# A change to a kernel

A Trainium2 kernel in raw Bass. Each change is traced through the code before it is run; then its result is given, and at the end why.

## The inputs

From the reference program:

~~~python
D_MODEL = 1024
BATCH = 1
SEQ = 512
DEPTH = 1
N_META = 16
BLOCK_Q = 128
A_HEADS = 8
A_HEAD_DIM = 64
A_WIDTH = A_HEADS * A_HEAD_DIM
IDX_HEADS = 8
IDX_DIM = 64
TOPK_MAX = 256
B_HEADS = 8
B_NOPE = 64
B_ROPE = 32
B_V = 64
B_WIDTH = B_HEADS * B_V
Q_LORA = 256
KV_LORA = 128
ROPE_THETA = 10000.0
REL_BUCKETS = 32
REL_MAX_DIST = 128
D_MIX = A_WIDTH + B_WIDTH
IN_SPLITS = (
    A_WIDTH,
    A_WIDTH,
    A_WIDTH,
    A_WIDTH,
    IDX_HEADS * IDX_DIM,
    IDX_DIM,
    IDX_HEADS,
    Q_LORA,
    KV_LORA,
    B_ROPE,
    B_WIDTH,
)
D_IN = sum(IN_SPLITS)
IN_OFFSETS = tuple(int(v) for v in np.cumsum(IN_SPLITS)[:-1])
ALPHA = (2.0 * DEPTH) ** 0.25
BETA = (8.0 * DEPTH) ** -0.25
LN_EPS = 1e-5
RMS_EPS = 1e-6
NEG = float(np.finfo(np.float32).min)
kernel_name = "hymba_dsa_mla_deepnorm"
_drawn_inputs = setup_inputs
def setup_inputs(seed: int = 0) -> dict:
    key = jax.random.key(seed)
    ks = jax.random.split(key, 16)
    f32 = jnp.float32
    nrm = lambda k, shape: jax.random.normal(k, shape, dtype=f32)
    return {
        "x": nrm(ks[0], (BATCH, SEQ, D_MODEL)),
        "meta_tokens": nrm(ks[1], (N_META, D_MODEL)),
        "ln_emb_g": 1.0 + 0.02 * nrm(ks[2], (D_MODEL,)),
        "ln_emb_b": 0.02 * nrm(ks[3], (D_MODEL,)),
        "w_in": nrm(ks[4], (DEPTH, D_MODEL, D_IN)) * D_MODEL ** -0.5,
        "w_uq": nrm(ks[5], (DEPTH, Q_LORA, B_HEADS * (B_NOPE + B_ROPE))) * Q_LORA ** -0.5,
        "q_norm_g": 1.0 + 0.02 * nrm(ks[6], (DEPTH, Q_LORA)),
        "w_ukv": nrm(ks[7], (DEPTH, KV_LORA, B_HEADS * (B_NOPE + B_V))) * KV_LORA ** -0.5,
        "kv_norm_g": 1.0 + 0.02 * nrm(ks[8], (DEPTH, KV_LORA)),
        "rel_bias": 0.2 * nrm(ks[9], (REL_BUCKETS, A_HEADS)),
        "w_out": nrm(ks[10], (DEPTH, D_MIX, D_MODEL)) * (D_MIX ** -0.5) * BETA,
        "ln_post_g": 1.0 + 0.02 * nrm(ks[11], (DEPTH, D_MODEL)),
        "ln_post_b": 0.02 * nrm(ks[12], (DEPTH, D_MODEL)),
    }
def setup_inputs(seed=0):
    import zlib
    import numpy as np
    out = dict(_drawn_inputs(seed))
    spreads = {}
    factors = {'ln_emb_g': 2.732,
     'ln_emb_b': 2.824,
     'q_norm_g': 8.0,
     'kv_norm_g': 8.0,
     'rel_bias': 8.0,
     'ln_post_g': 2.829,
     'ln_post_b': 2.887}
    for name, (base, spread) in spreads.items():
        noise = np.random.default_rng([zlib.crc32(name.encode()), seed]).standard_normal(out[name].shape)
        drawn = base * np.exp(spread * noise) if base else spread * noise
        out[name] = __import__('jax').numpy.asarray(drawn.astype(out[name].dtype))
    for name, factor in factors.items():
        out[name] = (out[name] * factor).astype(out[name].dtype)
    return out
~~~

## The kernel

This version passes the check below. Parts that the changes do not touch are left out, as marked.

~~~python
import math
from contextlib import ExitStack
import concourse.bass as bass
import concourse.mybir as mybir
import numpy as np
F32 = mybir.dt.float32
F32R = mybir.dt.float32r
BF16 = mybir.dt.bfloat16
ALU = mybir.AluOpType
ACT = mybir.ActivationFunctionType
AX_X = mybir.AxisListType.X
P = 128
D = 1024
DC = D // P
META = 16
NQ = 512
T = META + NQ
QT = NQ // P
TILES = [(4, META), (0, P), (1, P), (2, P), (3, P)]
CUT = (512, 512, 512, 320)
HIGH_BY_DVE = (2, 4, 6)
HEADS = 8
HD = 64
PAIRS = HEADS // 2
ROPE = 32
QL = 256
KVL = 128
TOPK = 128
PICKED = TOPK - META
ROUNDS = PICKED // 8
BUCKETS = 32
ALPHA = 2.0 ** 0.25
LN_EPS = 1e-5
RMS_EPS = 1e-6
SCALE_A = HD ** -0.5
SCALE_B = (HD + ROPE) ** -0.5
SCALE_W = HEADS ** -0.5
MASKED = -float(2.0 ** 100)
FUTURE = -1e38
TAKEN = -3.4e38
QA, KA, VA, GA, QI, KI, WI, CQ, CKV, KPE, GB = 0, 512, 1024, 1536, 2048, 2560, 2624, 2632, 2888, 3016, 3048
CHUNKS = [(128 * j, min(128, T - 128 * j)) for j in range(5)]
NK = [META + 128 * (i + 1) for i in range(QT)]
POFF = [0, 144, 416, 816]
PW = 1344
SOFF = [800, 0, 1024, 272]
UNITS = [[3, 1, 0], [2]]
CO = [0, 512, 912, 1184, 1328]
IOFF = [896, 1024, 512, 0]
IW = 1280
VECW = 656
RING = 4
RAW = 3
BLOCKS = ([("cq", 0), ("cq", 1), ("ckv", 0), ("kpe", 0), ("ki", 0)] + [("qi", p) for p in range(PAIRS)]
          + [("gate", c) for c in range(DC)] + [("uqpe", 0), ("uv", 0), ("uqk", 1)])
BLOCKS += [("va", 0), ("va", 1), ("va", 2), ("va", 3), ("uqk", 3)]
for _p in range(PAIRS):
    BLOCKS += [("qa", _p), ("ka", _p)]
BLOCKS += [("out", g) for g in range(8)]
WIDE = {("cq", 0), ("ckv", 0), ("va", 0), ("va", 2)}
EXTRA = [("out", 4), ("out", 5)]
NB = {b: n for n, b in enumerate(BLOCKS)}
UP = [(("uv", 0), 4), (("uqk", 1), 0), (("uqk", 1), 3), (("uqk", 3), 0)]
SLOT, PREV = [], []
_pos, _owner = 0, {}
for _b in BLOCKS:
    if _b in WIDE and _pos % 2:
        _pos += 1
    if _b in EXTRA:
        SLOT.append(RING + EXTRA.index(_b))
        PREV.append(None)
        continue
    SLOT.append(_pos % RING)
    PREV.append(_owner.get(_pos % RING))
    _owner[_pos % RING] = len(SLOT) - 1
    _pos += 1
LOW_BY_DVE = [n >= NB["qa", 1] and b not in (("out", 1), ("out", 3)) for n, b in enumerate(BLOCKS)]
def last_reader(b):
    kind, n = BLOCKS[b]
    return {"cq": ("cq", 0, 4), "ckv": ("ckv", 0, 4), "kpe": ("ckv", 0, 4), "ki": ("ki", 0, 1),
            "uqpe": ("qpe", 1, 1), "uv": ("kn", 0, 1), "uqk": ("kn", 2 if n == 1 else 3, 1), "va": ("va", n // 2, 4),
            "ka": ("ka", n, 1), "out": ("out", n, 3)}.get(kind, (kind, n, 0))
def schedule():
    order, loaded = [], [0]
    def need(block, extra=0):
        while loaded[0] < len(BLOCKS) and (loaded[0] <= NB[block] or extra):
            prev = PREV[loaded[0]]
            if (prev is not None and ("J",) + last_reader(prev) not in order
                    or BLOCKS[loaded[0]] in EXTRA and ("S", 2 * HEADS - 1) not in order):
                assert loaded[0] > NB[block], (block, BLOCKS[prev])
                break
            extra -= loaded[0] > NB[block]
            order.append(("W", loaded[0]))
            loaded[0] += 1
    def job(kind, n=0, m=0, extra=1):
        block = {"cq": ("cq", 1), "ckv": ("kpe", 0), "ki": ("ki", 0), "qpe": ("uqpe", 0), "uv": ("uv", 0),
                 "qn": UP[n % PAIRS][0], "kn": UP[n % PAIRS][0], "va": ("va", 2 * n + 1)}.get(kind, (kind, n))
        need(block)
        order.append(("J", kind, n, m))
        need(block, extra)
    for t in range(5):
        job("cq", 0, t)
    for t in range(5):
        job("ckv", 0, t)
    order.append(("RMS",))
    job("ki", 0, 0)
    job("ki", 0, 1)
    job("qi", 0)
    job("qi", 1)
    order.append(("LOW", 0))
    job("gate", 0)
    order.append(("LOW", 1))
    rounds = list(range(ROUNDS))
    for h in range(HEADS):
        order.append(("I", h))
        if h in (2, 4):
            job("gate", h // 2)
        if h in (1, 3):
            job("qi", h // 2 + 2)
        if h % 2:
            order.append(("RES", h // 2))
    for c in range(3, DC):
        job("gate", c)
        order.append(("TOPK", rounds.pop(0)))
        if c % 2:
            order.append(("TOPK", rounds.pop(0)))
    for g in range(2):
        job("qpe", g, 0)
        job("qpe", g, 1)
    order.append(("TOPK", rounds.pop(0)))
    for t in range(5):
        job("uv", 0, t)
    order.append(("ZERO",))
    job("qn", 0)
    job("kn", 0, 0)
    job("kn", 0, 1)
    va = [(g, t) for g in range(2) for t in range(5)]
    outs = [(g, t) for g in range(4) for t in range(QT)]
    for g in range(2 * HEADS):
        p = (g % HEADS) // 2
        more = p + 1 < PAIRS
        if g < HEADS:
            jobs = [("va", *va.pop(0)) for _ in range((2, 1, 1, 1, 2, 1, 2, 0)[g])]
            if g % 2 and more:
                jobs = [("qn", p + 1)] + jobs + [("kn", p + 1, 0), ("kn", p + 1, 1)]
            if g == HEADS - 1:
                jobs = [("qa", 0), ("ka", 0, 0), ("ka", 0, 1)]
        elif more:
            jobs = [("ka", p + 1, 0), ("ka", p + 1, 1)] if g % 2 else [("qa", p + 1)]
        else:
            jobs = [("out", *outs.pop(0)) for _ in range(6)]
        order += [("S", g), ("X", g)]
        values = [("PV", g - 2)] if g >= 2 else []
        if g < HEADS - 1:
            order += [("R", g)]
            if g == 0:
                order.append(("TOPK", rounds.pop(0)))
            if jobs[0][0] == "qn":
                job(*jobs.pop(0), extra=0)
            order += values
        elif not more:
            order += values
            job(*jobs.pop(0), extra=0)
            order += [("R", g)]
        else:
            order += [("R", g)]
        if g == HEADS - 1:
            order.append(("BIAS",))
        for j in jobs:
            job(*j, extra=int(j[0] == "out"))
        if HEADS - 1 <= g and more:
            order += values
        if g:
            order.append(("TP", g - 1))
        need(BLOCKS[0], 2)
        if g < HEADS and rounds:
            order.append(("TOPK", rounds.pop(0)))
        if g == HEADS - 3:
            assert not rounds
            order.append(("MASK",))
        if g == 2 * HEADS - 3:
            order += [("MIX", c) for c in (4, 5, 6, 7)]
        if g == 2 * HEADS - 2:
            order += [("MIX", 0), ("MIX", 1)]
    order += [("PV", 2 * HEADS - 2), ("TP", 2 * HEADS - 1), ("MIX", 2)]
    while outs:
        job("out", *outs.pop(0))
    order.append(("PV", 2 * HEADS - 1))
    need(("out", 5))
    order += [("EARLY", 0), ("EARLY", 1), ("MIX", 3)]
    for t in range(QT):
        job("out", 4, t)
        job("out", 5, t)
        order.append(("LNA", t))
        if t:
            order.append(("LNC", t - 1))
        job("out", 6, t)
        job("out", 7, t)
        order.append(("LNB", t))
    order.append(("LNC", QT - 1))
    return order
ORDER = schedule()
JOBS = [s[1:] for s in ORDER if s[0] == "J"]
NJ = {j: n for n, j in enumerate(JOBS)}
EMPTY = {"cq": (1, 0), "ckv": (1, 0), "ki": (2, 2), "qi": (2, 2), "gate": (1, 0), "qpe": (0, 1), "uv": (1, 0),
         "qn": (1, 1), "kn": (1, 1), "va": (1, 0), "qa": (2, 2), "ka": (4, 4), "out": (0, 1)}
BY_ACT, BY_DVE = [0], [0]
for _j in JOBS:
    BY_ACT.append(BY_ACT[-1] + EMPTY[_j[0]][0])
    BY_DVE.append(BY_DVE[-1] + EMPTY[_j[0]][1])
BLOCK_OF = {"cq": lambda n, m: [("cq", 0), ("cq", 1)], "ckv": lambda n, m: [("ckv", 0), ("kpe", 0)],
            "ki": lambda n, m: [("ki", 0)], "qpe": lambda n, m: [("uqpe", 0)], "uv": lambda n, m: [("uv", 0)],
            "qn": lambda n, m: [UP[n][0]], "kn": lambda n, m: [UP[n][0]],
            "va": lambda n, m: [("va", 2 * n), ("va", 2 * n + 1)]}
MIXED = [s[1] for s in ORDER if s[0] == "MIX"]
LAST_JOB = [NJ[last_reader(_b)] for _b in range(len(BLOCKS))]
LAST_IN_JOB = max(n for n, j in enumerate(JOBS) if j[0] != "out")
TOPK_OPS = 2 * QT
def build(nc, x, meta, ln_emb_g, ln_emb_b, rel_bias, ln_post_g, ln_post_b, weights, gains, onehot, cos_t,
          sin_t, out):
    bias_dram = nc.dram_tensor("bias_by_distance", (HEADS, P, VECW), F32, kind="Internal").ap()
    ctx = ExitStack()
    with ctx:
        def sb(name, shape, dt=F32, into=None):
            return (into or ctx).enter_context(nc.sbuf_tensor(name, shape, dt))
        def sem(name):
            return ctx.enter_context(nc.semaphore(name))
        res = sb("res", [P, QT, D])
        hh = sb("hh", [P, DC, T], F32R)
        hl = sb("hl", [P, DC, T], F32R)
        raw = sb("raw", [P, RAW, DC, P])
        wh = sb("wh", [P, DC, RING * P], F32R)
        wl = sb("wl", [P, DC, RING * P], F32R)
        pr = sb("pr", [P, 2, PW])
        pt = sb("pt", [P, 2, PW])
# ... lines 236 to 290 left out
        ps_s = ctx.enter_context(nc.psum_tensor("ps_s", [P, 1536], F32))
        ps_t = ctx.enter_context(nc.psum_tensor("ps_t", [P, 1024], F32))
        ps_o = ctx.enter_context(nc.psum_tensor("ps_o", [P, 512], F32))
        ps_j = ctx.enter_context(nc.psum_tensor("ps_j", [P, 2, 512], F32))
# ... lines 295 to 326 left out
        job_mm = sem("job_mm")
        job_act = sem("job_act")
        job_dve = sem("job_dve")
        rope_t = sem("rope_t")
# ... lines 331 to 358 left out
        def hbank(c):
            return (ps_s[:, 512:1024], ps_o[:, :], ps_t[:, 512:1024], ps_j[:, 1, :])[c % 4]
        def lbank(k):
            return (ps_s if k % 2 == 0 else ps_t)[:, 0:T]
        def cells(buf, b):
            kind = BLOCKS[b][0]
            rows = {"uv": 7, "uqk": 6 if BLOCKS[b][1] == 1 else 3}.get(kind, DC)
            cols = {"kpe": 72, "ki": HD}.get(kind, P)
            return buf[:, 0:rows, 0:cols]
        def raw_of(b):
            return cells(raw[:, b % RAW, :, :], b)
        def ring_of(high, b):
            buf, slot = (wh if high else wl), SLOT[b]
            if slot >= RING:
                buf, slot = (wxh if high else wxl), slot - RING
            return cells(buf[:, :, slot * P:slot * P + P], b)
        def low_made(eng, b):
            eng.wait_ge(w_low, LOW_BY_DVE[:b + 1].count(False))
            if any(LOW_BY_DVE[:b + 1]):
                eng.wait_ge(w_low_dve, LOW_BY_DVE[:b + 1].count(True))
        def slot_free(eng, b):
            if PREV[b] is not None:
                eng.wait_ge(job_mm, LAST_JOB[PREV[b]] + 1)
            if SLOT[b] >= RING:
                eng.wait_ge(s_neg, 4 * HEADS)
        def low_part(eng, b, done):
            eng.wait_ge(w_high, b + 1)
            slot_free(eng, b)
            eng.tensor_tensor(ring_of(False, b), raw_of(b), ring_of(True, b).bitcast(F32),
                              ALU.subtract).then_inc(done, 1)
        def high_part(act, b):
            act.wait_ge(raw_in[b % RAW], 16 * (b // RAW + 1))
            slot_free(act, b)
            act.activation(ring_of(True, b), raw_of(b), ACT.Copy).then_inc(w_high, 1)
        def q_free(act, kind, n):
            if kind == "qi" and n >= 2:
                act.wait_ge(i_mm, 3 * (2 * n - 2))
            if kind == "qa":
                act.wait_ge(i_mm, 3 * HEADS)
                if n >= 2:
                    act.wait_ge(s_mm, 2 * (HEADS + 2 * n - 2))
        def k_free(act, n):
            if n:
                act.wait_ge(s_mm, 2 * (HEADS + 2 * n))
            else:
                act.wait_ge(s_mm, 2 * HEADS)
                act.wait_ge(job_mm, NJ["kn", PAIRS - 1, 1] + 1)
                act.wait_ge(rope_t, 2)
                act.wait_ge(low_dve, 5)
                act.wait_ge(qpe_in, 32 * PAIRS)
        block = ctx.enter_context(nc.Block())
        @block.sync
        def _(sp):
# ... lines 412 to 416 left out
            sp.dma_start(oh_sb, onehot).then_inc(oh_in, 16)
            for b in range(len(BLOCKS)):
                if b >= RAW:
                    low_made(sp, b - RAW)
# ... lines 421 to 440 left out
        def _(pool):
# ... lines 442 to 455 left out
            for stage, *arg in ORDER:
                if stage == "W":
                    if not LOW_BY_DVE[arg[0]]:
                        low_part(pool, arg[0], w_low)
                elif stage == "RES":
# ... lines 461 to 470 left out
                elif stage == "R":
                    g = arg[0]
                    k = g % 2
                    for n, i in enumerate(UNITS[0] + UNITS[1]):
                        a = pr[:, k, POFF[i]:POFF[i] + NK[i]]
                        if n in (0, 3):
# ... lines 477 to 487 left out
        def _(act):
            def spread_bias(h):
                src = bass.AP(bias_dram.tensor, h * P * VECW, [[VECW - 1, P], [1, T]])
                act.dma_start(bias[:, h, :], src).then_inc(bias_in[h], 16)
# ... lines 492 to 504 left out
            for c in range(DC):
# ... lines 506 to 508 left out
                act.activation(tmp[:, c % 2, :], hbank(c), ACT.Identity, bias=bcol[:, c:c + 1],
                               scale=gcol[:, c:c + 1]).then_inc(h_aff, 1)
                if c not in HIGH_BY_DVE:
                    act.wait_ge(h_aff, c + 1)
                    act.activation(hh[:, c, META:T], tmp[:, c % 2, :], ACT.Copy).then_inc(h_high_act, 1)
# ... lines 514 to 520 left out
            for stage, *arg in ORDER:
# ... lines 522 to 524 left out
                elif stage == "J":
# ... lines 526 to 530 left out
                    if kind == "cq":
                        r = CHUNKS[m][1]
                        act.activation(low[0:r, m, 0:QL], bank[0:r, 0:QL], ACT.Copy).then_inc(job_act, 1)
                    elif kind == "ckv":
                        r = CHUNKS[m][1]
                        act.activation(low[0:r, m, QL:QL + 200], bank[0:r, 0:200], ACT.Copy).then_inc(job_act, 1)
                    elif kind == "ki":
                        for v in range(2):
                            act.activation(ki[HD * v:HD * v + HD, v, 264 * m:264 * m + 264], bank[0:HD, 0:264],
                                           ACT.Copy).then_inc(job_act, 1)
                    elif kind in ("qi", "qa"):
                        q_free(act, kind, n)
                        for e in range(2):
                            act.activation(qs[0:HD, n % 2, e, :], bank[HD * e:HD * e + HD, :], ACT.Copy,
                                           scale=SCALE_A).then_inc(job_act, 1)
                    elif kind == "gate":
                        if n == 0:
                            act.wait_ge(vec_out, 16)
                        act.activation(mix[:, n, :], bank, ACT.Silu).then_inc(job_act, 1)
                    elif kind == "uv":
                        r = CHUNKS[m][1]
                        act.activation(v_b[0:r, m, :], bank[0:r, :], ACT.Copy).then_inc(job_act, 1)
                    elif kind == "qn":
                        act.wait_ge(rope_t, n // 2 + 1)
                        if n:
                            act.wait_ge(s_mm, 4 * n)
                        for e in range(2):
                            r = 32 * ((2 * n + e) % 4)
                            act.dma_start(q_b[HD:HD + 32, e, :], qpe[r:r + 32, n // 2, :]).then_inc(qpe_in, 16)
                        act.activation(q_b[0:HD, 0, :], bank[0:HD, :], ACT.Copy).then_inc(job_act, 1)
                    elif kind == "kn":
                        if n:
                            act.wait_ge(s_mm, 4 * n)
                        act.activation(k_b[0:HD, 0, 264 * m:264 * m + 264], bank[0:HD, 0:264],
                                       ACT.Copy).then_inc(job_act, 1)
                    elif kind == "va":
                        r = CHUNKS[m][1]
                        if n == 0 and m == 0:
                            act.wait_ge(i_mm, 3 * HEADS)
                            act.wait_ge(i_add, 4)
                        act.activation(v_a[0:r, m, 256 * n:256 * n + 256], bank[0:r, 0:256],
                                       ACT.Copy).then_inc(job_act, 1)
                    elif kind == "ka":
                        k_free(act, n)
                        for e in range(2):
                            for v in range(2):
                                act.activation(ks[HD * v:HD * v + HD, e, v, 264 * m:264 * m + 264],
                                               bank[HD * e:HD * e + HD, 0:264], ACT.Copy).then_inc(job_act, 1)
                elif stage == "BIAS":
                    act.wait_ge(vec_out, 16)
# ... lines 581 to 586 left out
                elif stage == "RMS":
                    act.wait_ge(ssq, 10)
                    for k, n in enumerate((QL, KVL)):
                        act.activation(rq[:, k, :], sq[:, k, :], ACT.Sqrt, bias=eps_rms[:, 0:1],
                                       scale=1.0 / n).then_inc(root, 1)
# ... lines 592 to 605 left out
                elif stage == "I":
                    h = arg[0]
                    for u in range(3):
                        act.wait_ge(i_mm, 3 * h + u + 1)
                        if h >= 2:
                            act.wait_ge(i_add, 4 * (h - 1))
                        elif h == 0 and u == 0:
                            act.wait_ge(low_t, 4)
                        w = (512, 512, 256)[u]
                        act.activation(pr[:, h % 2, 512 * u:512 * u + w], ps_s[:, 512 * u:512 * u + w],
                                       ACT.Relu).then_inc(i_relu, 1)
                elif stage == "X":
                    g = arg[0]
                    k = g % 2
                    if HEADS <= g < 2 * HEADS - 1:
                        spread_bias(g - HEADS + 1)
                    for n, i in enumerate(UNITS[0] + UNITS[1]):
                        act.wait_ge(s_neg, 2 * g + (1 if n < 3 else 2))
                        if n == 0 and 2 <= g <= HEADS:
                            act.wait_ge(t_mm, 3 * (g - 1))
                        if n == 0 and g >= 2:
                            act.wait_ge(r_done, 2 * (g - 1))
                        if n == 0 and g < 2:
                            act.wait_ge(i_add, 4 * HEADS)
                        dst = pr[:, k, POFF[i]:POFF[i] + NK[i]]
# ... lines 631 to 660 left out
        def _(dve):
            dve.memset(eps_ln[:, :], LN_EPS).then_inc(eps, 1)
            dve.memset(eps_rms[:, :], RMS_EPS).then_inc(eps, 1)
            dve.wait_ge(eps, 2)
            for n in range(6):
                if n < 5:
                    t, r = TILES[n]
                    src = x_meta if t == 4 else res[:, t, :]
                    dve.wait_ge(x_in[t], 16)
                    dve.bn_stats(st[0:r, t, 0, :], src[0:r, 0:512]).then_inc(bn_s, 1)
                    dve.bn_stats(st[0:r, t, 1, :], src[0:r, 512:1024]).then_inc(bn_s, 1)
                if n:
                    u, q = TILES[n - 1]
                    dve.wait_ge(root, n)
                    dve.reciprocal(rstd[0:q, u:u + 1], rstd[0:q, u:u + 1]).then_inc(shift, 1)
                if n < 5:
                    dve.wait_ge(bn_s, 2 * n + 2)
                    dve.bn_aggr(mv[0:r, t, :], st[0:r, t, :, :].rearrange("p a b -> p (a b)")).then_inc(stats, 1)
                if n:
                    dve.wait_ge(shift, 2 * n - 1)
                    dve.scalar_tensor_tensor(out=nmr[0:q, u:u + 1], in0=mv[0:q, u, 0:1], scalar=-1.0,
                                             in1=rstd[0:q, u:u + 1], op0=ALU.mult, op1=ALU.mult).then_inc(shift, 1)
            mt = iw[:, 1024:1024 + P].rearrange("p (c n) -> p c n", c=DC)
            pm = ps_t[:, 0:P].rearrange("p (c n) -> p c n", c=DC)
            dve.wait_ge(par_in, 32)
            dve.wait_ge(x_t, 1)
            dve.tensor_tensor(mt, pm, gcol[:, :].unsqueeze(2).broadcast_to((P, DC, META)), ALU.mult).then_inc(meta_s, 1)
            dve.wait_ge(meta_s, 1)
            dve.tensor_tensor(mt, mt, bcol[:, :].unsqueeze(2).broadcast_to((P, DC, META)), ALU.add).then_inc(meta_s, 1)
            dve.wait_ge(meta_s, 2)
            dve.tensor_copy(hh[:, :, 0:META], mt).then_inc(meta_s, 1)
            dve.wait_ge(meta_s, 3)
            dve.tensor_tensor(hl[:, :, 0:META], mt, hh[:, :, 0:META].bitcast(F32), ALU.subtract).then_inc(meta_s, 1)
            for c in range(DC):
                if c in HIGH_BY_DVE:
                    dve.wait_ge(h_aff, c + 1)
                    dve.tensor_copy(hh[:, c, META:T], tmp[:, c % 2, :]).then_inc(h_high, 1)
                    dve.wait_ge(h_high, len([d for d in HIGH_BY_DVE if d <= c]))
                else:
                    dve.wait_ge(h_high_act, c + 1 - len([d for d in HIGH_BY_DVE if d <= c]))
                dve.tensor_tensor(hl[:, c, META:T], tmp[:, c % 2, :], hh[:, c, META:T].bitcast(F32),
                                  ALU.subtract).then_inc(h_low, 1)
            for stage, *arg in ORDER:
                if stage == "W":
                    if LOW_BY_DVE[arg[0]]:
                        low_part(dve, arg[0], w_low_dve)
                elif stage == "J":
                    kind, n, m = arg
                    j = NJ[kind, n, m]
                    bank = ps_j[:, j % 2, :]
                    if EMPTY[kind][1]:
                        dve.wait_ge(job_mm, j + 1)
                    if kind in ("cq", "ckv"):
                        r, k, w = CHUNKS[m][1], int(kind == "ckv"), (KVL if kind == "ckv" else QL)
                        a = low[0:r, m, QL * k:QL * k + w]
                        dve.wait_ge(job_act, BY_ACT[j + 1])
                        if kind == "cq" and m == 0:
                            dve.wait_ge(made, 6)
                        if k or m:
                            dve.wait_ge(ssq, 5 * k + m)
                        dve.tensor_tensor_reduce(tmp[0:r, 1, 0:w], a, a, 1.0, 0.0, ALU.mult, ALU.add,
                                                 sq[0:r, k, m:m + 1]).then_inc(ssq, 1)
                    elif kind == "ki":
                        dve.wait_ge(job_act, BY_ACT[j + 1])
                        s = slice(264 * m, 264 * m + 264)
                        for v in range(2):
                            dve.tensor_tensor(ki[HD - HD * v:P - HD * v, v, s], bank[0:HD, 0:264],
                                              ki[HD * v:HD * v + HD, v, s].bitcast(F32),
                                              ALU.subtract).then_inc(job_dve, 1)
                    elif kind in ("qi", "qa"):
                        dve.wait_ge(job_act, BY_ACT[j + 1])
                        for e in range(2):
                            dve.scalar_tensor_tensor(out=qs[HD:P, n % 2, e, :], in0=bank[HD * e:HD * e + HD, :],
                                                     scalar=SCALE_A, in1=qs[0:HD, n % 2, e, :].bitcast(F32),
                                                     op0=ALU.mult, op1=ALU.subtract).then_inc(job_dve, 1)
                    elif kind == "qpe":
                        tab = sin_sb if m else cos_sb
                        dve.wait_ge(tab_in, 32)
                        if n and not m:
                            dve.wait_ge(rope_t, n)
                        dve.tensor_tensor(tmp[:, m, :], bank, tab[:, META:T], ALU.mult).then_inc(job_dve, 1)
                        if m:
                            dve.wait_ge(job_dve, BY_DVE[j + 1])
                            dve.tensor_tensor(qpe[:, n, :], tmp[:, 0, :], tmp[:, 1, :], ALU.add).then_inc(rope_t, 1)
                    elif kind == "qn":
                        if n:
                            dve.wait_ge(s_mm, 4 * n)
                        dve.tensor_copy(q_b[0:HD, 1, :], bank[HD:P, :]).then_inc(job_dve, 1)
                    elif kind == "kn":
                        if n:
                            dve.wait_ge(s_mm, 4 * n)
                        dve.tensor_copy(k_b[0:HD, 1, 264 * m:264 * m + 264], bank[HD:P, 0:264]).then_inc(job_dve, 1)
                    elif kind == "ka":
                        dve.wait_ge(job_act, BY_ACT[j + 1])
                        s = slice(264 * m, 264 * m + 264)
                        for e in range(2):
                            for v in range(2):
                                dve.tensor_tensor(ks[HD - HD * v:P - HD * v, e, v, s],
                                                  bank[HD * e:HD * e + HD, 0:264],
                                                  ks[HD * v:HD * v + HD, e, v, s].bitcast(F32),
                                                  ALU.subtract).then_inc(job_dve, 1)
                    elif kind == "out":
                        y = res[:, m, 256 * (n % 4):256 * (n % 4) + 256]
                        if n == 0:
                            dve.wait_ge(res_done, 2 * m + 2)
                        if n < 4:
                            dve.scalar_tensor_tensor(out=y, in0=y, scalar=ALPHA, in1=bank[:, 0:256], op0=ALU.mult,
                                                     op1=ALU.add).then_inc(job_dve, 1)
                        else:
                            dve.wait_ge(job_dve, BY_DVE[NJ["out", n - 4, m] + 1])
                            dve.tensor_tensor(y, y, bank[:, 0:256], ALU.add).then_inc(job_dve, 1)
                elif stage == "RMS":
                    dve.wait_ge(root, 7)
                    dve.reciprocal(rq[:, :, :], rq[:, :, :]).then_inc(ssq, 1)
                    dve.wait_ge(ssq, 11)
                    for t, (_, r) in enumerate(CHUNKS):
                        for k, (a, b) in enumerate([(0, QL), (QL, QL + KVL)]):
                            dve.tensor_scalar(low[0:r, t, a:b], low[0:r, t, a:b], rq[0:r, k, t:t + 1], None,
                                              ALU.mult).then_inc(ssq, 1)
                elif stage == "LOW":
                    for c in range(2) if arg[0] == 0 else ():
                        dve.wait_ge(low_act, c + 1)
                        dve.scalar_tensor_tensor(out=cql[:, c, :], in0=lbank(c)[:, META:T], scalar=qg[:, c:c + 1],
                                                 in1=cqh[:, c, :].bitcast(F32), op0=ALU.mult,
                                                 op1=ALU.subtract).then_inc(low_dve, 1)
                    if arg[0] == 0:
                        continue
                    dve.wait_ge(low_act, 3)
                    dve.scalar_tensor_tensor(out=ckl[:, :], in0=lbank(2), scalar=kvg[:, 0:1],
                                             in1=ckh[:, :].bitcast(F32), op0=ALU.mult,
                                             op1=ALU.subtract).then_inc(low_dve, 1)
                    dve.wait_ge(low_act, 4)
                    dve.wait_ge(tab_in, 32)
                    dve.tensor_tensor(k_b[64:96, 0, :], lbank(3)[0:32, :], cos_sb[0:32, :], ALU.mult).then_inc(kp, 1)
                    dve.tensor_tensor(k_b[64:96, 1, :], lbank(3)[32:64, :], sin_sb[32:64, :],
                                      ALU.mult).then_inc(low_dve, 1)
                    dve.wait_ge(kp, 1)
                    dve.wait_ge(low_dve, 4)
                    dve.tensor_tensor(k_b[64:96, 0, :], k_b[64:96, 0, :], k_b[64:96, 1, :], ALU.add).then_inc(kp, 1)
                    dve.wait_ge(kp, 2)
                    dve.tensor_copy(k_b[64:96, 1, :], k_b[64:96, 0, :]).then_inc(low_dve, 1)
                elif stage == "I":
                    h = arg[0]
                    if h == 0:
                        dve.wait_ge(wi_cp, 1)
                        dve.wait_ge(made, 10)
                        dve.wait_ge(vec_mm, 2)
                    for n, (i, u) in enumerate([(3, 0), (2, 1), (0, 1), (1, 2)]):
                        s = slice(IOFF[i], IOFF[i] + P * (i + 1))
                        dve.wait_ge(i_relu, 3 * h + u + 1)
                        if h:
                            dve.wait_ge(i_add, 4 * (h - 1) + n + 1)
                        dve.scalar_tensor_tensor(out=iw[:, s], in0=pr[:, h % 2, s], scalar=wi[:, i, h:h + 1],
                                                 in1=iw[:, s] if h else ci[:, NQ - P * (i + 1):NQ],
                                                 op0=ALU.mult, op1=ALU.add).then_inc(i_add, 1)
                elif stage == "TOPK":
                    r = arg[0]
                    if r == 0:
# ... lines 819 to 836 left out
                elif stage == "S":
# ... lines 838 to 845 left out
                    n = 0
                    for u, tiles in enumerate(UNITS):
                        dve.wait_ge(s_mm, 2 * g + u + 1)
                        n0 = n
# ... lines 850 to 862 left out
                elif stage == "R":
                    g = arg[0]
                    k = g % 2
                    if g >= 2:
                        dve.wait_ge(scaled, 4 * (g - 1))
                    for u, (a, b) in enumerate([(0, 3), (3, 4)]):
                        dve.wait_ge(e_done, 4 * g + b)
                        dve.reciprocal(rden[:, k, a:b], den[:, k, a:b]).then_inc(r_done, 1)
                elif stage == "TP":
# ... lines 872 to 882 left out
                    last.then_inc(t_dve, 1)
                elif stage == "PV" and arg[0] % 2:
                    g = arg[0]
                    c = (g // 2 + 4) % 8
                    dve.wait_ge(o_mm, g + 1)
                    dve.wait_ge(job_act, BY_ACT[NJ["gate", c, 0] + 1])
                    dve.tensor_tensor(mix[:, c, :], ps_o[:, :], mix[:, c, :], ALU.mult).then_inc(o_mix, 1)
                elif stage == "MIX":
# ... lines 891 to 918 left out
        def _(pe):
# ... lines 920 to 926 left out
            pe.wait_ge(par_in, 32)
            for n, (a, b) in enumerate([(0, 512), (512, VECW)]):
                pe.matmul(ps_s[0:HEADS, 1024 * n:1024 * n + b - a], rb[:, :], oh_sb[:, a:b], start=True,
                          stop=True).then_inc(vec_mm, 1)
# ... lines 931 to 939 left out
            def passes(dst, weights, states, rows, flip=False, ready=None, part=(True, True)):
                (wa, wb), (ha, hb) = weights, states
                n, count = 0, 3 * len(rows)
                for r in rows:
                    if ready:
                        ready(r)
                    for w, h in ((wa, ha), (wa, hb), (wb, ha)):
                        a, b = (h(r), w(r)) if flip else (w(r), h(r))
                        last = pe.matmul(dst, a, b, start=n == 0 and part[0], stop=n == count - 1 and part[1])
                        n += 1
                return last
            def both(high, low_, f):
                return (lambda r: f(high, r)), (lambda r: f(low_, r))
            def output_part(n, m, start, end):
                high, low_, s = wh, wl, SLOT[NB["out", n]] * P
                if s >= RING * P:
                    high, low_, s = wxh, wxl, s - RING * P
                base = 4 if n < 4 else 0
                def ready(i):
                    pe.wait_ge(mix_h, MIXED.index(base + i) + 1)
                    pe.wait_ge(mix_l, MIXED.index(base + i) + 1)
                dst = ps_j[:, NJ["out", n, m] % 2, 0:256].rearrange("p (a n) -> p a n", a=2)
                return passes(dst, both(high, low_, lambda x, i: x[:, 2 * i:2 * i + 2, s:s + P]),
                              both(hh, hl, lambda x, i: x[:, base + i, m * P:m * P + P]), range(start, end),
                              flip=True, ready=ready if n in (0, 4, 5) and m == 0 else None, part=(start == 0, end == 4))
            for stage, *arg in ORDER:
                if stage == "EARLY":
                    n = 4 + arg[0]
                    j = NJ["out", n, 0]
                    pe.wait_ge(w_high, NB["out", n] + 1)
                    low_made(pe, NB["out", n])
                    pe.wait_ge(job_act, BY_ACT[j - 1])
                    pe.wait_ge(job_dve, BY_DVE[j - 1])
                    output_part(n, 0, 0, 3)
                elif stage == "J":
                    kind, n, m = arg
                    j = NJ[kind, n, m]
                    bank = ps_j[:, j % 2, :]
                    b = max(NB[x] for x in BLOCK_OF.get(kind, lambda n, m, k=kind: [(k, n)])(n, m))
                    first = min(NB[x] for x in BLOCK_OF.get(kind, lambda n, m, k=kind: [(k, n)])(n, m))
                    pe.wait_ge(w_high, b + 1)
                    low_made(pe, b)
                    if j >= 2:
                        pe.wait_ge(job_act, BY_ACT[j - 1])
                        if BY_DVE[j - 1]:
                            pe.wait_ge(job_dve, BY_DVE[j - 1])
                    s = SLOT[first] * P
                    if kind in ("cq", "ckv", "va", "out"):
                        w = {"cq": QL, "ckv": 200, "va": 256, "out": 256}[kind]
                        if kind == "out":
                            early = n in (4, 5) and m == 0
                            last = output_part(n, m, 3 if early else 0, 4)
                        else:
                            t0, r = CHUNKS[m]
                            last = passes(bank[0:r, 0:w], both(wh, wl, lambda x, c: x[:, c, s:s + w]),
                                          both(hh, hl, lambda x, c: x[:, c, t0:t0 + r]), range(DC), flip=True,
                                          ready=(lambda c: pe.wait_ge(h_low, c + 1)) if j == 0 else None)
                    elif kind in ("qi", "qa", "gate"):
                        last = passes(bank, both(wh, wl, lambda x, c: x[:, c, s:s + P]),
                                      both(hh, hl, lambda x, c: x[:, c, META:T]), range(DC))
# ... lines 1000 to 1003 left out
                    elif kind in ("qpe", "qn"):
                        if kind == "qpe" and n == 0 and m == 0:
                            pe.wait_ge(low_act, 2)
                            pe.wait_ge(low_dve, 2)
# ... lines 1008 to 1022 left out
                elif stage == "LOW":
                    pe.wait_ge(ssq, 21)
                    pe.wait_ge(vec_cp, 2)
                    for k in (2 * arg[0], 2 * arg[0] + 1):
                        a, b = [(0, P), (P, QL), (QL, QL + KVL), (QL + KVL, 456)][k]
                        if k >= 2:
                            pe.wait_ge(low_act, k - 1)
                            pe.wait_ge(low_dve, k - 1)
                        for t, (t0, r) in enumerate(CHUNKS):
                            last = pe.transpose(lbank(k)[0:b - a, t0:t0 + r], low[0:r, t, a:b], ident[0:r, 0:r])
                        last.then_inc(low_t, 1)
# ... lines 1034 to 1040 left out
                elif stage == "I":
                    h = arg[0]
                    if h == 0:
                        n = NJ["ki", 0, 1] + 1
                        pe.wait_ge(job_act, BY_ACT[n])
                        pe.wait_ge(job_dve, BY_DVE[n])
                        pe.wait_ge(low_act, 3)
                        pe.wait_ge(low_dve, 3)
                    if h % 2 == 0:
                        n = NJ["qi", h // 2, 0] + 1
                        pe.wait_ge(job_act, BY_ACT[n])
                        pe.wait_ge(job_dve, BY_DVE[n])
                    for u, tiles in enumerate([[3], [2, 0], [1]]):
                        if h:
                            pe.wait_ge(i_relu, 3 * (h - 1) + u + 1)
# ... lines 1056 to 1062 left out
                elif stage == "S":
                    g = arg[0]
                    e = g % 2
                    p = (g % HEADS) // 2
                    if g < HEADS and e == 0:
                        n = NJ["kn", p, 1] + 1
                        pe.wait_ge(job_act, BY_ACT[n])
                        pe.wait_ge(job_dve, BY_DVE[n])
                        pe.wait_ge(qpe_in, 32 * (p + 1))
                        if p == 0:
                            pe.wait_ge(low_dve, 5)
                    if g >= HEADS and e == 0:
                        n = max(NJ["ka", p, 1], NJ["qa", p, 0]) + 1
                        pe.wait_ge(job_act, BY_ACT[n])
                        pe.wait_ge(job_dve, BY_DVE[n])
                        if p == 0:
                            pe.wait_ge(masked, QT + 1)
                    for u, tiles in enumerate(UNITS):
                        if g == 0:
                            pe.wait_ge(i_relu, 3 * HEADS)
# ... lines 1083 to 1104 left out
                elif stage == "TP":
# ... lines 1106 to 1126 left out
                    pe.wait_ge(t_act, 2 * g + 1)
                    for n, (i, j) in enumerate([(2, 2), (3, 2), (3, 3)]):
                        a = POFF[i] + P * j
                        last = pe.transpose(ps_t[:, n * P:(n + 1) * P], src[:, a:a + P], ident[:, :])
                    last.then_inc(t_mm, 1)
                elif stage == "PV":
# ... lines 1133 to 1135 left out
                    if g == 0:
                        pe.wait_ge(wi_cp, 1)
                        pe.wait_ge(job_act, BY_ACT[NJ["uv", 0, 4] + 1])
                    if g == HEADS:
                        pe.wait_ge(job_act, BY_ACT[NJ["va", 1, 4] + 1])
                    if e == 0 and g:
                        pe.wait_ge(o_mix, g // 2)
                    pe.wait_ge(t_act, 2 * g + 2)
                    pe.wait_ge(t_dve, g + 1)
                    for j, (t0, r) in enumerate(CHUNKS):
                        q0 = max(0, P * j - META)
                        last = pe.matmul(ps_o[HD * e:HD * e + HD, q0:NQ], v[0:r, j, HD * h:HD * h + HD],
                                         pt[0:r, k, CO[j]:CO[j] + NQ - q0], start=j == 0, stop=j == 4)
                    last.then_inc(o_mm, 1)
def weight_blocks(w_in, w_uq, w_ukv, w_out):
    got = np.zeros((len(BLOCKS), P, DC, P), np.float32)
    win = w_in[0].reshape(DC, P, -1).transpose(1, 0, 2)
    wout = w_out[0].reshape(DC, P, -1).transpose(1, 0, 2)
    wuq = w_uq[0].reshape(2, P, HEADS, HD + ROPE).transpose(1, 0, 2, 3)
    wukv = w_ukv[0].reshape(P, HEADS, 2 * HD)
    swap = [*range(ROPE // 2, ROPE), *range(ROPE // 2)]
    for b, (kind, n) in enumerate(BLOCKS):
        if kind == "kpe":
            got[b, :, :, 0:32] = win[:, :, KPE:KPE + 32]
# ... lines 1160 to 1166 left out
        elif kind in ("uv", "uqk"):
            if kind == "uv":
                got[b, :, 0:4] = wukv[:, :, HD:].reshape(P, 4, P)
            for p, (block, row) in enumerate(UP):
                if block == (kind, n):
                    got[b, :, row:row + 2] = wuq[:, :, 2 * p:2 * p + 2, 0:HD].reshape(P, 2, P)
# ... lines 1173 to 1178 left out
        else:
            first = {"cq": CQ + n * P, "ckv": CKV, "qi": QI + n * P, "va": VA + n * P, "qa": QA + n * P,
                     "ka": KA + n * P, "gate": (GA if n < 4 else GB) + (n % 4) * P}[kind]
            got[b] = win[:, :, first:first + P]
    return got
def tables():
    half = BUCKETS // 2
    k = np.arange(VECW)
    dist = np.maximum(np.where(k <= T, NK[-1] - P - k, NK[-1] - P + VECW - k), 0)
    far = half + (np.log(np.maximum(dist, 1).astype(np.float32) / np.float32(half))
                  / np.float32(math.log(128 / half)) * np.float32(BUCKETS - half)).astype(np.int32)
    bucket = np.where(dist < half, dist, np.minimum(far, BUCKETS - 1))
    onehot = (np.arange(BUCKETS)[:, None] == bucket[None, :]).astype(np.float32)
    freq = np.float32(10000.0) ** (-np.arange(0, ROPE, 2, dtype=np.float32) / np.float32(ROPE))
    ang = np.arange(T, dtype=np.float32)[None, :] * freq.astype(np.float32)[:, None]
    cos, sin = np.cos(ang), np.sin(ang)
    return onehot, np.tile(np.concatenate([cos, cos]), (4, 1)), np.tile(np.concatenate([-sin, sin]), (4, 1))
NAMES = ["x", "meta_tokens", "ln_emb_g", "ln_emb_b", "rel_bias", "ln_post_g", "ln_post_b"]
def kernel(**inputs):
# ... lines 1198 to 1207 left out
    args = [nc.dram_tensor(n, a.shape, mybir.dt.from_np(a.dtype), kind="ExternalInput").ap()
            for n, a in arrays.items()]
    out = nc.dram_tensor("out", (1, NQ, D), F32, kind="ExternalOutput").ap()
# ... lines 1211 to 1214 left out
~~~

## The check

Each version is built for the chip and then run in the instruction-level simulator with its race detector on. The run must end, and the outputs must be finite and agree with the reference within bounds. A version can fail by a data race, a semaphore race, a deadlock, NaN or inf, wrong values, a read of memory that it has not written, or a refusal by the build. The simulator fills memory that was never written with NaN and refuses most reads of bytes that still belong to an earlier tile.

## Change 1, to the kernel above

~~~diff
--- before.py
+++ after.py
@@ -74,7 +74,7 @@
     PREV.append(_owner.get(_pos % RING))
     _owner[_pos % RING] = len(SLOT) - 1
     _pos += 1
-LOW_BY_DVE = [n >= NB["qa", 1] and b not in (("out", 1), ("out", 3)) for n, b in enumerate(BLOCKS)]
+LOW_BY_DVE = [b in (("out", 0), ("out", 2), ("out", 4)) for b in BLOCKS]
 def last_reader(b):
     kind, n = BLOCKS[b]
     return {"cq": ("cq", 0, 4), "ckv": ("ckv", 0, 4), "kpe": ("ckv", 0, 4), "ki": ("ki", 0, 1),
@@ -166,13 +166,16 @@
             order += [("R", g)]
         if g == HEADS - 1:
             order.append(("BIAS",))
+        if g >= HEADS - 1:
+            need(BLOCKS[0], 2)
         for j in jobs:
             job(*j, extra=int(j[0] == "out"))
         if HEADS - 1 <= g and more:
             order += values
         if g:
             order.append(("TP", g - 1))
-        need(BLOCKS[0], 2)
+        if g < HEADS - 1:
+            need(BLOCKS[0], 2)
         if g < HEADS and rounds:
             order.append(("TOPK", rounds.pop(0)))
         if g == HEADS - 3:
@@ -728,8 +731,8 @@
                                               ki[HD * v:HD * v + HD, v, s].bitcast(F32),
                                               ALU.subtract).then_inc(job_dve, 1)
                     elif kind in ("qi", "qa"):
-                        dve.wait_ge(job_act, BY_ACT[j + 1])
                         for e in range(2):
+                            dve.wait_ge(job_act, BY_ACT[j] + e + 1)
                             dve.scalar_tensor_tensor(out=qs[HD:P, n % 2, e, :], in0=bank[HD * e:HD * e + HD, :],
                                                      scalar=SCALE_A, in1=qs[0:HD, n % 2, e, :].bitcast(F32),
                                                      op0=ALU.mult, op1=ALU.subtract).then_inc(job_dve, 1)
@@ -751,9 +754,9 @@
                             dve.wait_ge(s_mm, 4 * n)
                         dve.tensor_copy(k_b[0:HD, 1, 264 * m:264 * m + 264], bank[HD:P, 0:264]).then_inc(job_dve, 1)
                     elif kind == "ka":
-                        dve.wait_ge(job_act, BY_ACT[j + 1])
                         s = slice(264 * m, 264 * m + 264)
                         for e in range(2):
+                            dve.wait_ge(job_act, BY_ACT[j] + 2 * e + 2)
                             for v in range(2):
                                 dve.tensor_tensor(ks[HD - HD * v:P - HD * v, e, v, s],
                                                   bank[HD * e:HD * e + HD, 0:264],
~~~

### Trace

1. The diff, hunk by hunk.
- Hunk 1: `LOW_BY_DVE` is now true only for ("out",0), ("out",2), ("out",4). Touches `w_low`, `w_low_dve`, `wl`, `wxl`, `raw`.
- Hunk 2: `need(BLOCKS[0], 2)` moves ahead of the jobs for g >= 7. Touches the positions of "W" stages in `ORDER`.
- Hunk 3: the DVE wait for "qi"/"qa" becomes `BY_ACT[j] + e + 1` inside the e loop. Touches `job_act`, `ps_j`, `qs`.
- Hunk 4: the DVE wait for "ka" becomes `BY_ACT[j] + 2 * e + 2`. Touches `job_act`, `ps_j`, `ks`.

2. Hunk 1, counts. `low_made` counts False and True entries of `LOW_BY_DVE[:b + 1]`. Pool runs `low_part` when the flag is False and DVE when it is True, each in "W" order. `NB["out", 0]` = 5+4+8+3+5+8 = 33. For b=33: `w_low` >= 33, `w_low_dve` >= 1. For b=36: 35 and 2. For b=40: 38 and 3. The counts equal the increments issued.

3. Hunk 1, operands and waits. Pool now subtracts for qa/ka blocks and for out 5, 6, 7. `raw`, `wh`, `wl` are SBUF. The allocation of `wxh`/`wxl` is left out. `slot_free(eng, b)` and `w_high >= b + 1` travel with `low_part`, so Pool waits on them itself. Can Pool block in a cycle? `need` appends ("W", b) only once the previous owner's last reader is in `order`, and an EXTRA block only after ("S", 15). Each wait of `slot_free` therefore points at an earlier stage.

4. Hunk 2. With `BLOCKS[0]`, `NB[block]` = 0 and `loaded[0] > 0`, so the assert holds and a blocked load merely breaks. At g=7 the loads precede the ka0 jobs, and a block whose slot is still unread is postponed. `job()` calls `need(block)` before its "J", which loads anything still missing. A postponed block has its `PREV` four ring positions back, read by an earlier job. At g=15 the call follows ("S", 15), so the EXTRA blocks remain loadable. On ACT, `high_part` waits on `raw_in`, which SP issues after `low_made(b - 3)`, an earlier "W". No cycle shows; the ACT "W" lines and the rest of SP are left out.

5. Hunk 3, semaphore values. `EMPTY["qi"]` = (2, 2). ACT runs, for e in 0, 1: `act.activation(qs[0:HD, n % 2, e, :], bank[HD * e:HD * e + HD, :], ...).then_inc(job_act, 1)`. First such job: j = 5+5+2 = 12, ("qi",0,0), bank `ps_j[:, 0, :]`. `BY_ACT[12]` = 5+5+2+2 = 14. The old wait was `BY_ACT[13]` = 16. The new waits are 15 for e=0 and 16 for e=1.

6. Hunk 3, data. DVE e=0 reads `qs[0:64, 0, 0, :]`, written by the copy that raises `job_act` to 15; only ACT increments that semaphore in the printed lines. It writes `qs[64:128, 0, 0, :]`. Is the `q_free` guard still inherited? `q_free(act, kind, n)` precedes the e=0 copy, so value 15 implies it passed. That write-after-read is closed.

7. Hunk 3, PSUM. After `job_act` = 15, DVE reads `bank[0:64, :]` while ACT's e=1 copy reads `bank[64:128, :]`, with nothing ordering the two. `ps_j` is [P, 2, 512] fp32, so `bank` is one 2 KiB bank. Is this a collision? The Trainium skill, "PSUM — Partial Sum Buffer", states that two engines collide on the same bank and 32-partition quadrant, reads against reads included, and that different quadrants of one bank ran clean. DVE touches quadrants 0-1, ACT quadrants 2-3: disjoint. DVE e=1 reads quadrants 2-3 only after 16, when ACT has finished with the bank.

8. Hunk 4. `EMPTY["ka"]` = (4, 4). With B = `BY_ACT[j]`, ACT copies (e,v) = (0,0), (0,1), (1,0), (1,1) raise B+1..B+4, reading `bank[64e:64e+64, 0:264]`. DVE e=0 waits for B+2: both copies from partitions 0-63 are done, and it reads `ks[0:64,0,0,s]` and `ks[64:128,0,1,s]`, both written. Its writes, `ks[64:128,0,0,s]` and `ks[0:64,0,1,s]`, lie in e=0, while ACT writes e=1. DVE e=1 waits for B+4, the old value. A wait of B+1 would have collided with copy (0,1); the `+ 2` excludes that. `k_free` precedes copy (0,0). The same holds for m=1 and for the last job ("ka",3,1).

9. Bank reuse. PE job j+2 waits on `job_act >= BY_ACT[j + 1]` and `job_dve >= BY_DVE[j + 1]`, totals this change leaves alone. DVE still waits for `job_mm >= j + 1` first.

10. Weighing. The counts of hunk 1 agree, and the reordering of hunk 2 keeps waits pointing backwards. The riskiest new access is DVE's read of `bank[0:64]` concurrent with ACT's read of `bank[64:128]`, first at ("qi",0,0). It is closed by the slice `bank[HD * e:HD * e + HD, :]` with the per-e wait, which keeps the engines in different quadrants. A detector that guards whole banks would report a conflict there; that is the main residual risk. The forecast is a pass.

Verdict before the run: it passes the check (chance of passing: 77 in 100).

### Result

The version passed the check.

## Why change 1 passed

A near version failed with a data race:

~~~text
PsumBankConflict: PSUM bank conflict (core 0): DVE READ(ps_j) and the earlier Activation READ(ps_j) both use PSUM bank 6, partitions 0-31, and nothing orders them: the earlier instruction is Activation instruction #46 and engine DVE is only synchronized with Activation instructions through #45.
Prior Instruction I-545 : ACT Activation out=[dt.float32r@ki_set+68112:[[1056, 64], [1, 264]]] in=[dt.float32@ps_j_set:[[1024, 64], [1, 264]], 0, 1, 0] func=ActivationFunctionType.Copy  update:S[job_act]++1
[cut]
~~~

From that version to this one:

~~~diff
--- before.py
+++ after.py
@@ -725,7 +725,7 @@
                                                  sq[0:r, k, m:m + 1]).then_inc(ssq, 1)
                     elif kind == "ki":
+                        dve.wait_ge(job_act, BY_ACT[j + 1])
                         s = slice(264 * m, 264 * m + 264)
                         for v in range(2):
-                            dve.wait_ge(job_act, BY_ACT[j] + v + 1)
                             dve.tensor_tensor(ki[HD - HD * v:P - HD * v, v, s], bank[0:HD, 0:264],
                                               ki[HD * v:HD * v + HD, v, s].bitcast(F32),
@@ -757,6 +757,6 @@
                         s = slice(264 * m, 264 * m + 264)
                         for e in range(2):
+                            dve.wait_ge(job_act, BY_ACT[j] + 2 * e + 2)
                             for v in range(2):
-                                dve.wait_ge(job_act, BY_ACT[j] + 2 * e + v + 1)
                                 dve.tensor_tensor(ks[HD - HD * v:P - HD * v, e, v, s],
                                                   bank[HD * e:HD * e + HD, 0:264],
~~~

The change could most easily break where DVE starts on a `ps_j` bank before ACT has left it. The deciding rule comes from the Trainium skill, "PSUM — Partial Sum Buffer": two engines must not be on one bank and 32-partition quadrant at once, reads included, while different quadrants of a bank may overlap. The message agrees, naming "PSUM bank 6, partitions 0-31".

For "qi"/"qa", ACT's copy e reads `bank[HD * e:HD * e + HD, :]`. After `BY_ACT[j] + e + 1` with e=0, ACT has only partitions 64-127 left while DVE reads 0-63. For "ka", two ACT copies read each half, and `dve.wait_ge(job_act, BY_ACT[j] + 2 * e + 2)` waits for both.

The near version used `BY_ACT[j] + v + 1` in "ki", where both ACT copies read `bank[0:HD, 0:264]`. DVE's v=0 read follows only the first copy. The named I-545 writes `ki_set` from `ps_j_set`, 64 partitions by 264, at offset 68112 = 64 × 1056 + 528, which is partition 64 and the v=1 half, so the v=1 copy of m=0, one instruction past DVE's synchronization (#46 against #45). This version keeps `BY_ACT[j + 1]` there, as the original kernel does. The near version's `2 * e + v + 1` in "ka" has the same flaw; its run does not show it, since "ki" comes earlier. The simulator pass settles nothing about the chip.

The trace in hindsight. The forecast was right. Steps 7 and 8 decided it: disjoint quadrants for "qi"/"qa", and B+2 rather than B+1 for "ka". The numbers recount: block 33, job 12, `BY_ACT[12]` = 14. The doubt in step 10 about a detector guarding whole banks is settled: the unordered reads of partitions 0-63 and 64-127 passed, and the message reports by bank and partition range. Step 8's claim that B+1 collides is not run for "ka"; the "ki" failure shows the same pattern. Step 3 rested on the left-out allocation of `wxh`/`wxl`, step 4 on left-out ACT "W" and SP lines, step 6 on printed increments of `job_act` only.

To carry over. When one wait before a second engine's PSUM reads is split into per-piece waits, list the partitions that the first engine's remaining reads of that bank touch. The count must cover every read in the same quadrants, not only the copy whose output is needed.
